# A change to a kernel

A Trainium2 kernel in Tile for eight cores. Each change is traced through the code before it is run; then its result is given, and at the end why.

## The inputs

From the reference program:

~~~python
D_MODEL = 1024
BATCH = 1
SEQ = 4096
DEPTH = 1
D_MIX = D_MODEL
D_POOL = D_MIX // 2
D_MLSTM = D_MIX - D_POOL
POOL_WINDOWS = (2, 4, 8, 16)
N_POOL_GROUPS = len(POOL_WINDOWS)
POOL_GROUP_DIM = D_POOL // N_POOL_GROUPS
N_HEADS = 4
HEAD_DIM = D_MLSTM // N_HEADS
CONV_WIDTH = 4
CHUNK = 128
EPS = 1e-6
OFF_U = 0
OFF_ZP = OFF_U + D_POOL
OFF_Q = OFF_ZP + D_POOL
OFF_K = OFF_Q + D_MLSTM
OFF_V = OFF_K + D_MLSTM
OFF_O = OFF_V + D_MLSTM
OFF_ZM = OFF_O + D_MLSTM
OFF_G = OFF_ZM + D_MLSTM
D_IN_PROJ = OFF_G + 2 * N_HEADS
kernel_name = "hymba_pool_mlstm_adaln_block"
_drawn_inputs = setup_float32
def setup_float32(seed: int = 0) -> dict:
    key = jax.random.key(0)
    ks = jax.random.split(key, 16)
    nrm = jax.random.normal
    f32 = jnp.float32
    x = nrm(ks[0], (BATCH, SEQ, D_MODEL), f32)
    c = nrm(ks[1], (BATCH, D_MODEL), f32)
    norm_g = 1.0 + 0.02 * nrm(ks[2], (DEPTH, D_MODEL), f32)
    w_ada = 0.5 * D_MODEL ** -0.5 * nrm(ks[3], (DEPTH, D_MODEL, 3 * D_MODEL), f32)
    b_ada = 0.01 * nrm(ks[4], (DEPTH, 3 * D_MODEL), f32)
    w_in = D_MODEL ** -0.5 * nrm(ks[5], (DEPTH, D_MODEL, D_IN_PROJ), f32)
    b_igate = 0.1 * nrm(ks[6], (DEPTH, N_HEADS), f32)
    b_fgate = jnp.linspace(3.0, 6.0, N_HEADS, dtype=f32)[None, :] + 0.1 * nrm(ks[7], (DEPTH, N_HEADS), f32)
    b_gates = jnp.concatenate([b_igate, b_fgate], axis=-1)
    conv_w = 0.5 * nrm(ks[8], (DEPTH, CONV_WIDTH, 2 * D_MLSTM), f32)
    conv_b = 0.02 * nrm(ks[9], (DEPTH, 2 * D_MLSTM), f32)
    w_pool = POOL_GROUP_DIM ** -0.5 * nrm(ks[10], (DEPTH, N_POOL_GROUPS, POOL_GROUP_DIM, POOL_GROUP_DIM), f32)
    ls_pool = 1.0 + 0.1 * nrm(ks[11], (DEPTH, D_POOL), f32)
    mh_norm_g = 1.0 + 0.02 * nrm(ks[12], (DEPTH, D_MLSTM), f32)
    w_out = D_MIX ** -0.5 * nrm(ks[13], (DEPTH, D_MIX, D_MODEL), f32)
    final_g = 1.0 + 0.02 * nrm(ks[14], (D_MODEL,), f32)
    return {"x": x, "c": c, "norm_g": norm_g, "w_ada": w_ada, "b_ada": b_ada,
            "w_in": w_in, "b_gates": b_gates, "conv_w": conv_w, "conv_b": conv_b,
            "w_pool": w_pool, "ls_pool": ls_pool, "mh_norm_g": mh_norm_g,
            "w_out": w_out, "final_g": final_g}
def setup_float32(seed=0):
    import zlib
    import numpy as np
    out = dict(_drawn_inputs(seed))
    spreads = {}
    factors = {'norm_g': 8.0,
     'b_ada': 8.0,
     'conv_b': 64.0,
     'ls_pool': 3.945,
     'mh_norm_g': 64.0,
     'final_g': 8.827,
     'conv_w': 3.968}
    for name, (base, spread) in spreads.items():
        noise = np.random.default_rng([zlib.crc32(name.encode()), seed]).standard_normal(out[name].shape)
        drawn = base * np.exp(spread * noise) if base else spread * noise
        out[name] = __import__('jax').numpy.asarray(drawn.astype(out[name].dtype))
    for name, factor in factors.items():
        out[name] = (out[name] * factor).astype(out[name].dtype)
    return out
def setup_inputs():
    return {k: jnp.asarray(v).astype(jnp.bfloat16) for k, v in setup_float32(0).items()}
~~~

## The kernel

This version passes the check below.

~~~python
import numpy as np
import ml_dtypes
import concourse.bass as bass
from concourse import mybir
F32 = mybir.dt.float32
BF = mybir.dt.bfloat16
AF = mybir.ActivationFunctionType
ALU = mybir.AluOpType
GROUPS = [list(range(8))]
D = 1024
NT = 256
HALO = 16
NH = NT + HALO
EPS = 1e-6
KAPPA = 0.25 / float(np.sqrt(128.0))
OFF = {"u": 0, "zp": 512, "q": 1024, "k": 1536, "v": 2048, "o": 2560, "zm": 3072, "g": 3584}
C_FLAG, C_INV, C_MA, C_OA, C_OB, C_MB, C_N = 0, 1, 65, 73, 89, 105, 121
def input_shard_spec():
    ax = ("core_a", "core_b", "hbm")
    return {"w_ada": (None, None, ax), "b_ada": (None, ax)}
def _core_table():
    t = np.zeros((8, 128, C_N), np.float32)
    for r in range(8):
        t[r, :, C_FLAG] = 0.0 if r == 0 else 1.0
        for g in range(4):
            w = 2 ** (g + 1)
            pos = np.arange(1, 17) if r == 0 else np.full(16, 100)
            t[r, :, C_INV + 16 * g:C_INV + 16 * (g + 1)] = 1.0 / np.minimum(pos, w)
        t[r, :, C_MA:C_MA + r] = 1.0
        t[r, :, C_OA + r] = 1.0
        t[r, :, C_OB + 8 + r] = 1.0
        t[r, :, C_MB:C_MB + 8 + r] = 1.0
    return t
def kernel(tc, ins, outs):
    nc = tc.nc
    from contextlib import ExitStack
    with ExitStack() as st:
        cst = st.enter_context(tc.tile_pool(name="cst", bufs=1))
        wk = st.enter_context(tc.tile_pool(name="wk", bufs=2))
        psum = st.enter_context(tc.tile_pool(name="ps", bufs=1, space=bass.MemoryType.PSUM))
        _body(tc, nc, ins, outs, cst, wk, psum, st)
def _body(tc, nc, ins, outs, cst, wk, psum, st):
    setup_cm = tc.tile_pool(name='setup', bufs=1)
    stp = setup_cm.__enter__()
    pid = nc.sync.partition_id()
    x, out = ins["x"], outs[0]
    identb_d = nc.inline_tensor(np.eye(128, dtype=ml_dtypes.bfloat16), name="identb")
    identf_d = nc.inline_tensor(np.eye(128, dtype=np.float32), name="identf")
    sel = np.zeros((128, 4, 128), np.float32)
    for h in range(4):
        for q in (0, 32, 64):
            sel[q + h, h, :] = -1.0
    sel_d = nc.inline_tensor(sel.astype(ml_dtypes.bfloat16), name="selneg")
    self32 = np.zeros((4, 4, 128), np.float32)
    for h in range(4):
        self32[h, h, :] = 1.0
    self_d = nc.inline_tensor(self32, name="self32")
    gsel = np.zeros((8, 3, 128), np.float32)
    for i in range(3):
        gsel[5 + i, i, :] = 1.0
    gsel_d = nc.inline_tensor(gsel.astype(ml_dtypes.bfloat16), name="gsel")
    cm = np.where(np.arange(128)[None, :] >= np.arange(128)[:, None], 0.0, -1e30)
    cm_d = nc.inline_tensor(cm.astype(ml_dtypes.bfloat16), name="cmask")
    ct_d = nc.inline_tensor(_core_table(), name="coretab")
    prm_r = stp.tile([64, 128], BF, name="prm_r")
    nc.sync.dma_start(out=prm_r[0:8, :], in_=ins["c"][0, :].rearrange("(k p) -> k p", p=128))
    wada = stp.tile([128, 8, 384], BF, name="wada")
    nc.sync.dma_start(out=wada[:], in_=ins["w_ada"][0].rearrange("(k p) c -> p k c", p=128))
    identb = cst.tile([128, 128], BF, name="identb_s")
    nc.scalar.dma_start(out=identb[:], in_=identb_d[:])
    identf = stp.tile([128, 128], F32, name="identf_s")
    nc.scalar.dma_start(out=identf[:], in_=identf_d[:])
    bada = stp.tile([1, 384], BF, name="bada")
    nc.scalar.dma_start(out=bada[:], in_=ins["b_ada"][:, :])
    nc.gpsimd.dma_start(out=prm_r[8:16, :], in_=ins["norm_g"][0, :].rearrange("(k p) -> k p", p=128))
    nc.gpsimd.dma_start(out=prm_r[16:24, :], in_=ins["conv_b"][0, :].rearrange("(k p) -> k p", p=128))
    nc.gpsimd.dma_start(out=prm_r[24:28, :], in_=ins["ls_pool"][0, :].rearrange("(k p) -> k p", p=128))
    nc.gpsimd.dma_start(out=prm_r[28:32, :], in_=ins["mh_norm_g"][0, :].rearrange("(k p) -> k p", p=128))
    nc.gpsimd.dma_start(out=prm_r[32:64, :], in_=ins["conv_w"][0].rearrange("j (k p) -> (j k) p", p=128))
    xt = cst.tile([128, 4, D], BF, name="xt")
    xh = stp.tile([32, D], BF, name="xh")
    for p in range(2):
        nc.sync.dma_start(
            out=xt[:, 2 * p:2 * p + 2, :],
            in_=x[0, bass.ds(pid * NT + 2048 * p, NT), :].rearrange("(t q) d -> q t d", q=128))
    nc.sync.dma_start(out=xh[0:16, :], in_=x[0, bass.ds((pid * NT + 4096 - HALO) % 4096, HALO), :])
    nc.sync.dma_start(out=xh[16:32, :], in_=x[0, bass.ds(pid * NT + 2048 - HALO, HALO), :])
    ct = cst.tile([128, C_N], F32, name="ct")
    nc.sync.dma_start(out=ct[:], in_=ct_d[bass.ds(pid, 1), :, :].rearrange("o p c -> p (o c)"))
    win = {}
    wv = ins["w_in"][0].rearrange("(k p) c -> p k c", p=128)
    wg = stp.tile([128, 8, 8], BF, name="w_g")
    nc.sync.dma_start(out=wg[:], in_=wv[:, :, OFF["g"]:OFF["g"] + 8])
    for nm in ("k", "v", "q", "u", "zp", "zm", "o"):
        win[nm] = cst.tile([128, 8, 512], BF, name=f"w_{nm}")
        nc.sync.dma_start(out=win[nm][:], in_=wv[:, :, OFF[nm]:OFF[nm] + 512])
    wo = cst.tile([128, 8, D], BF, name="wo")
    nc.sync.dma_start(out=wo[:], in_=ins["w_out"][0].rearrange("(k p) c -> p k c", p=128))
    wpool = cst.tile([128, 4, 128], BF, name="wpool")
    nc.gpsimd.dma_start(out=wpool[:], in_=ins["w_pool"][0].rearrange("g c d -> c g d"))
    selneg = cst.tile([128, 4, 128], BF, name="selneg_s")
    nc.gpsimd.dma_start(out=selneg[:], in_=sel_d[:])
    self_s = stp.tile([4, 4, 128], F32, name="self_s")
    nc.gpsimd.dma_start(out=self_s[:], in_=self_d[:])
    gsel_s = stp.tile([8, 3, 128], BF, name="gsel_s")
    nc.gpsimd.dma_start(out=gsel_s[:], in_=gsel_d[:])
    bg = stp.tile([4, 2], BF, name="bg")
    nc.gpsimd.dma_start(out=bg[:, 0:1], in_=ins["b_gates"][0, 0:4].unsqueeze(1))
    nc.gpsimd.dma_start(out=bg[:, 1:2], in_=ins["b_gates"][0, 4:8].unsqueeze(1))
    cmask = cst.tile([128, 128], BF, name="cmask_s")
    nc.gpsimd.dma_start(out=cmask[:], in_=cm_d[:])
    fgb = cst.tile([128, D], BF, name="fgb")
    nc.gpsimd.dma_start(out=fgb[:], in_=ins["final_g"][:].unsqueeze(0).to_broadcast([128, D]))
    lneps = cst.tile([128, 1], F32, name="lneps")
    nc.vector.memset(lneps[:], float(np.log(EPS)))
    mhalf = cst.tile([128, 8], F32, name="mhalf")
    nc.vector.memset(mhalf[:], -0.5)
    ones = stp.tile([4, NT], F32, name="ones")
    nc.vector.memset(ones[:], 1.0)
    def ps_pj(shape, dt=F32):
        return psum.tile(shape, dt, name="pj", tag="pj", bufs=3)
    def ps_tr(shape, dt=BF):
        return psum.tile(shape, dt, name="tr", tag="tr", bufs=1)
    def ps_sd(shape, dt=F32):
        return psum.tile(shape, dt, name="sd", tag="sd", bufs=2)
    def ps_nm(shape, dt=F32):
        return psum.tile(shape, dt, name="nm", tag="nm", bufs=2)
    mm = nc.tensor.matmul
    prm = cst.tile([128, 64], F32, name="prm")
    pt = ps_tr([128, 64])
    nc.tensor.transpose(pt[:, 0:8], prm_r[0:8, :], identb[0:8, 0:8])
    ccol = stp.tile([128, 8], F32, name="ccol")
    nc.vector.tensor_copy(ccol[:], pt[:, 0:8])
    tch = stp.tile([128, 8], F32, name="tch")
    nc.scalar.activation(tch[:], ccol[:], AF.Tanh, scale=0.5)
    nc.vector.tensor_scalar(out=tch[:], in0=tch[:], scalar1=0.5, scalar2=0.5, op0=ALU.mult, op1=ALU.add)
    scb = stp.tile([128, 8], BF, name="scb")
    nc.vector.tensor_mul(scb[:], tch[:], ccol[:])
    mps = ps_pj([1, 384])
    for k in range(8):
        mm(mps[:], scb[:, k:k + 1], wada[:, k, :], start=(k == 0), stop=(k == 7))
    modrow = stp.tile([1, 384], F32, name="modrow")
    nc.vector.tensor_add(modrow[:], mps[:], bada[:])
    modall = stp.tile([8, 384], F32, name="modall")
    with tc.collective(replica_groups=GROUPS, shared_outs=[modall[:]], sems=1) as cc:
        inc = cc.remote_dma_broadcast_einops(modall[:], modrow[:], remote_sem=cc.sems[0],
                                             repeat="R p c -> S (R p) c")
        cc.wait_inc(cc.sems[0], inc, acquire=[modall[:]])
    hT = stp.tile([128, 8, 2 * NH], BF, name="hT")
    junk = hT[:].rearrange("p k c -> p (k c)")[:, 0:D]
    ssx = stp.tile([128, 5], F32, name="ssx")
    nc.vector.memset(ssx[:], 1.0)
    for i in range(4):
        nc.scalar.activation(junk, xt[:, i, :], AF.Square, accum_out=ssx[:, i:i + 1])
    nc.scalar.activation(junk[0:32, :], xh[:], AF.Square, accum_out=ssx[0:32, 4:5])
    rsx = cst.tile([128, 5], F32, name="rsx")
    nc.vector.tensor_scalar(out=ssx[:], in0=ssx[:], scalar1=1.0 / D, scalar2=EPS, op0=ALU.mult, op1=ALU.add)
    nc.gpsimd.tensor_tensor(out=rsx[:], in0=ssx[:], in1=mhalf[:, 0:5], op=ALU.pow)
    xn = stp.tile([128, 4, D], BF, name="xn")
    xnh = xh
    for i in range(4):
        nc.vector.tensor_scalar(out=xn[:, i, :], in0=xt[:, i, :], scalar1=rsx[:, i:i + 1], scalar2=None, op0=ALU.mult)
    nc.vector.tensor_scalar(out=xnh[:], in0=xh[:], scalar1=rsx[0:32, 4:5], scalar2=None, op0=ALU.mult)
    pt2 = ps_tr([128, 64])
    nc.tensor.transpose(pt2[:], prm_r[:], identb[0:64, 0:64])
    nc.vector.tensor_copy(prm[:], pt2[:])
    for k in range(8):
        tp = ps_tr([128, 2, NH])
        nc.tensor.transpose(tp[:, :, 0:HALO], xnh[:, k * 128:(k + 1) * 128], identb[0:32, 0:32])
        for i in range(4):
            c0 = HALO + (i % 2) * 128
            nc.tensor.transpose(tp[:, i // 2, c0:c0 + 128], xn[:, i, k * 128:(k + 1) * 128], identb[:])
        if k % 2 == 0:
            nc.vector.tensor_copy(hT[:, k, :], tp[:].rearrange("p a c -> p (a c)"))
        else:
            nc.scalar.copy(hT[:, k, :], tp[:].rearrange("p a c -> p (a c)"))
    mtp = ps_pj([128, 3, 8])
    for j in range(3):
        nc.tensor.transpose(mtp[:, j, :], modall[:, j * 128:(j + 1) * 128], identf[0:8, 0:8])
    modc = cst.tile([128, 8, 3], F32, name="modc")
    nc.vector.tensor_copy(modc[:], mtp[:].rearrange("p j r -> p r j"))
    mcf = modc[:].rearrange("p r j -> p (r j)")
    s1 = cst.tile([128, 8], F32, name="s1")
    nc.vector.scalar_tensor_tensor(out=s1[:], in0=mcf[:, 8:16], scalar=1.0, in1=prm[:, 8:16], op0=ALU.add, op1=ALU.mult)
    hM = cst.tile([128, 8, 2 * NH], BF, name="hM")
    for k in range(8):
        nc.vector.tensor_scalar(out=hM[:, k, :], in0=hT[:, k, :], scalar1=s1[:, k:k + 1], scalar2=mcf[:, k:k + 1],
                                op0=ALU.mult, op1=ALU.add)
        nc.vector.tensor_scalar(out=hM[:, k, 0:HALO], in0=hM[:, k, 0:HALO], scalar1=ct[:, C_FLAG:C_FLAG + 1],
                                scalar2=None, op0=ALU.mult)
    hMp = hM[:].rearrange("p k (a c) -> p k a c", a=2)
    modb = stp.tile([8, 384], BF, name="modb")
    nc.vector.tensor_copy(modb[:], modall[:])
    gateb = stp.tile([128, D], BF, name="gateb")
    pos = 0
    for i, (c0, c1) in enumerate(((128, 384), (0, 384), (0, 384))):
        gp = ps_pj([128, 384])
        mm(gp[:, 0:c1 - c0], gsel_s[:, i, :], modb[:, c0:c1], start=True, stop=True)
        nc.scalar.copy(gateb[:, pos:pos + c1 - c0], gp[:, 0:c1 - c0])
        pos += c1 - c0
    gi = ps_sd([4, 2, NT])
    gf = ps_sd([4, 2, NT])
    for k in range(8):
        mm(gi[:], wg[:, k, 0:4], hMp[:, k, :, HALO:NH], start=(k == 0), stop=(k == 7))
    for k in range(8):
        mm(gf[:], wg[:, k, 4:8], hMp[:, k, :, HALO:NH], start=(k == 0), stop=(k == 7))
    bgf = stp.tile([4, 2], F32, name="bgf")
    nc.vector.tensor_copy(bgf[:], bg[:])
    ab = stp.tile([4, 2, NT], F32, name="ab")
    nc.scalar.activation(ab[:], gf[:], AF.Abs, bias=bgf[:, 1:2])
    nc.scalar.activation(ab[:], ab[:], AF.Exp, scale=-1.0)
    nc.scalar.activation(ab[:], ab[:], AF.Ln, bias=1.0)
    lf = stp.tile([4, 2, NT], F32, name="lf")
    nc.vector.tensor_scalar(out=lf[:], in0=gf[:], scalar1=bgf[:, 1:2], scalar2=0.0, op0=ALU.add, op1=ALU.min)
    nc.vector.tensor_sub(lf[:], lf[:], ab[:])
    bc = ab
    rows = stp.tile([96, 2, NT], F32, name="rows")
    nc.gpsimd.memset(rows[:], 0.0)
    av = rows[0:4]
    gl = stp.tile([4, 2, NT], F32, name="gl")
    for p in range(2):
        nc.vector.tensor_tensor_scan(bc[:, p, :], ones[:], lf[:, p, :], 0.0, ALU.mult, ALU.add)
    nc.vector.scalar_tensor_tensor(out=av, in0=gi[:], scalar=bgf[:, 0:1], in1=bc[:], op0=ALU.add, op1=ALU.subtract)
    for p in range(2):
        nc.vector.tensor_tensor_scan(gl[:, p, :], ones[:], av[:, p, :], -1e30, ALU.mult, ALU.max)
    gs = stp.tile([4, 2, 2], F32, name="gs")
    nc.vector.tensor_copy(gs[:, :, 0:1], bc[:, :, NT - 1:NT])
    nc.vector.tensor_copy(gs[:, :, 1:2], gl[:, :, NT - 1:NT])
    ga = stp.tile([4, 8, 4], F32, name="ga")
    with tc.collective(replica_groups=GROUPS, shared_outs=[ga[:]], sems=1) as cc:
        inc = cc.remote_dma_broadcast_einops(ga[:], gs[:].rearrange("h p b -> h (p b)"), remote_sem=cc.sems[0],
                                             repeat="R p c -> S p R c")
        cc.wait_inc(cc.sems[0], inc, acquire=[ga[:]])
    gv = ga[:].rearrange("h r (p b) -> h p r b", b=2)
    Bv = stp.tile([4, 16], F32, name="Bv")
    nc.vector.tensor_copy(Bv[:].rearrange("h (p r) -> h p r", p=2), gv[:, :, :, 0])
    cB = stp.tile([4, 16], F32, name="cB")
    nc.vector.tensor_tensor_scan(cB[:], ones[:, 0:16], Bv[:], 0.0, ALU.mult, ALU.add)
    cBx = stp.tile([4, 16], F32, name="cBx")
    nc.vector.tensor_sub(cBx[:], cB[:], Bv[:])
    X = stp.tile([4, 16], F32, name="X")
    nc.vector.tensor_tensor(out=X[:].rearrange("h (p r) -> h p r", p=2), in0=gv[:, :, :, 1],
                            in1=cBx[:].rearrange("h (p r) -> h p r", p=2), op=ALU.subtract)
    Mx = stp.tile([4, 17], F32, name="Mx")
    nc.vector.memset(Mx[:], 0.0)
    nc.vector.tensor_tensor_scan(Mx[:, 1:17], ones[:, 0:16], X[:], 0.0, ALU.mult, ALU.max)
    own = stp.tile([4, 4], F32, name="own")
    tmp16 = stp.tile([4, 16], F32, name="tmp16")
    for i, (src, oh) in enumerate(((Mx, C_OA), (Mx, C_OB), (cBx, C_OA), (cBx, C_OB))):
        nc.vector.tensor_mul(tmp16[:], src[:, 0:16], ct[0:4, oh:oh + 16])
        nc.vector.reduce_sum(own[:, i:i + 1], tmp16[:], axis=mybir.AxisListType.X)
    cf = stp.tile([4, 26], F32, name="cf")
    nc.vector.tensor_add(cf[:, 24:26], own[:, 0:2], own[:, 2:4])
    nc.vector.tensor_scalar(out=cf[:, 0:8], in0=X[:, 0:8], scalar1=own[:, 0:1], scalar2=0.0, op0=ALU.subtract, op1=ALU.min)
    nc.vector.tensor_scalar(out=cf[:, 8:24], in0=X[:], scalar1=own[:, 1:2], scalar2=0.0, op0=ALU.subtract, op1=ALU.min)
    nc.scalar.activation(cf[:, 0:24], cf[:, 0:24], AF.Exp)
    nc.vector.tensor_mul(cf[:, 0:8], cf[:, 0:8], ct[0:4, C_MA:C_MA + 8])
    nc.vector.tensor_mul(cf[:, 8:24], cf[:, 8:24], ct[0:4, C_MB:C_MB + 16])
    cfp = ps_pj([128, 4, 26])
    for h in range(4):
        mm(cfp[:, h, :], self_s[:, h, :], cf[:], start=True, stop=True)
    cfb = cst.tile([128, 4, 26], F32, name="cfb")
    nc.vector.tensor_copy(cfb[:], cfp[:])
    g3 = cst.tile([96, 2, NT], BF, name="g3")
    nc.gpsimd.memset(g3[:], 0.0)
    gg = gl
    res = lf
    for p in range(2):
        nc.vector.tensor_scalar(out=rows[32:36, p, :], in0=av[:, p, :], scalar1=gl[:, p, NT - 1:NT], scalar2=None, op0=ALU.subtract)
    for p in range(2):
        nc.vector.tensor_scalar(out=gg[:, p, :], in0=gl[:, p, :], scalar1=cf[:, 24 + p:25 + p], scalar2=None, op0=ALU.max)
    nc.vector.tensor_add(rows[64:68], bc[:], gg[:])
    nc.vector.tensor_copy(g3[0:4], gg[:])
    nc.vector.tensor_sub(res[:], gg[:], g3[0:4])
    g3m = stp.tile([4, 2, NT], BF, name="g3m")
    nc.vector.tensor_copy(g3m[:], res[:])
    nc.vector.tensor_copy(g3[32:36], g3m[:])
    nc.vector.tensor_sub(g3[64:68], res[:], g3m[:])
    cols = cst.tile([128, 4, 96], F32, name="cols")
    for i in range(4):
        cp = ps_pj([128, 96])
        nc.tensor.transpose(cp[:], rows[:, i // 2, (i % 2) * 128:(i % 2 + 1) * 128], identf[0:96, 0:96])
        nc.vector.tensor_copy(cols[:, i, :], cp[:])
    wse = cst.tile([128, 4, 4], F32, name="wse")
    nc.scalar.activation(wse[:], cols[:, :, 32:36], AF.Exp)
    e3 = cst.tile([128, 4, 4], F32, name="e3")
    nc.vector.tensor_scalar(out=e3[:], in0=cols[:, :, 64:68], scalar1=-43.0, scalar2=None, op0=ALU.max)
    nc.scalar.activation(e3[:], e3[:], AF.Exp, scale=-2.0, bias=lneps[:])
    sc = cst.tile([128, 8], F32, name="sc")
    nc.vector.tensor_scalar(out=sc[:, 0:4], in0=prm[:, 24:28], scalar1=0.5, scalar2=None, op0=ALU.mult)
    nc.vector.tensor_scalar(out=sc[:, 4:8], in0=prm[:, 28:32], scalar1=0.25, scalar2=None, op0=ALU.mult)
    def proj_ch(nm, b, p, full=True):
        ps = ps_pj([128, NH])
        lo = 0 if full else HALO
        for k in range(8):
            mm(ps[:, lo:NH], win[nm][:, k, b * 128:(b + 1) * 128], hMp[:, k, p, lo:NH], start=(k == 0), stop=(k == 7))
        return ps
    def proj_tok(nm, tt, p):
        ps = ps_pj([128, 512])
        for k in range(8):
            mm(ps[:], hMp[:, k, p, HALO + tt * 128:HALO + (tt + 1) * 128], win[nm][:, k, :], start=(k == 0), stop=(k == 7))
        return ps
    def conv_silu(ps, cb, dst):
        acc = wk.tile([128, NT], F32, name="cacc", tag="cacc", bufs=3)
        nc.scalar.activation(acc[:], ps[:, HALO:NH], AF.Identity, scale=prm[:, 32 + 24 + cb:33 + 24 + cb], bias=prm[:, 16 + cb:17 + cb])
        for j in (2, 1, 0):
            nc.vector.scalar_tensor_tensor(out=acc[:], in0=ps[:, HALO - 3 + j:NH - 3 + j], scalar=prm[:, 32 + 8 * j + cb:33 + 8 * j + cb],
                                           in1=acc[:], op0=ALU.mult, op1=ALU.add)
        th = wk.tile([128, NT], BF, name="cth", tag="cth", bufs=2)
        nc.scalar.activation(th[:], acc[:], AF.Tanh, scale=0.5)
        nc.vector.scalar_tensor_tensor(out=dst, in0=th[:], scalar=1.0, in1=acc[:], op0=ALU.add, op1=ALU.mult)
    wog = wo
    for k in range(8):
        for n in range(2):
            sl = slice(n * 512, (n + 1) * 512)
            nc.gpsimd.tensor_tensor(out=wo[:, k, sl], in0=wo[:, k, sl], in1=gateb[:, sl], op=ALU.mult)
    setup_cm.__exit__(None, None, None)
    late = st.enter_context(tc.tile_pool(name="late", bufs=1))
    PP = [cst, late]
    S = [dict() for _ in range(2)]
    slots = [PP[p].tile([128, 8, 516], BF, name=f"slots{p}") for p in range(2)]
    def stage_kv(p):
        s = S[p]
        s["kT"] = cst.tile([128, 4, NT], BF, name="kT")
        s["qT"] = PP[p].tile([128, 4, NT], BF, name=f"qT{p}")
        s["v1"] = PP[p].tile([128, 2, 4, 130], BF, name=f"v1{p}")
        s["vw"] = cst.tile([128, 2, 4, 130], BF, name="vw")
        nc.gpsimd.memset(s["v1"][:, :, :, 128:130], 1.0)
        for b in range(4):
            conv_silu(proj_ch("k", b, p), 4 + b, s["kT"][:, b, :])
        for tt in range(2):
            ps = proj_tok("v", tt, p)
            nc.scalar.copy(s["v1"][:, tt, :, 0:128], ps[:].rearrange("p (h v) -> p h v", h=4))
            for h in range(4):
                nc.vector.tensor_scalar(out=s["vw"][:, tt, h, :], in0=s["v1"][:, tt, h, :],
                                        scalar1=wse[:, 2 * p + tt, h:h + 1], scalar2=None, op0=ALU.mult)
    def stage_q(p):
        for b in range(4):
            conv_silu(proj_ch("q", b, p), b, S[p]["qT"][:, b, :])
    def stage_state(p):
        s = S[p]
        kt = wk.tile([128, 2, 4, 128], BF, name="ktok", tag="ktok", bufs=1)
        for tt in range(2):
            tp = ps_tr([128, 4, 128])
            for h in range(4):
                nc.tensor.transpose(tp[:, h, :], s["kT"][:, h, tt * 128:(tt + 1) * 128], identb[:])
            nc.scalar.copy(kt[:, tt], tp[:])
        cs = cst.tile([128, 4, 129], BF, name="cs")
        for hp in range(2):
            ps = ps_nm([128, 2, 129])
            for hh in range(2):
                h = 2 * hp + hh
                for tt in range(2):
                    mm(ps[:, hh, :], kt[:, tt, h, :], s["vw"][:, tt, h, 0:129], start=(tt == 0), stop=(tt == 1))
            nc.scalar.copy(cs[:, 2 * hp:2 * hp + 2, :], ps[:])
        with tc.collective(replica_groups=GROUPS, shared_outs=[slots[p][:]], sems=1) as cc:
            inc = cc.remote_dma_broadcast_einops(slots[p][:], cs[:].rearrange("p h v -> p (h v)"), remote_sem=cc.sems[0],
                                                 repeat="R p c -> S p R c")
            cc.wait_inc(cc.sems[0], inc, acquire=[slots[p][:]])
    def stage_pool(p):
        s = S[p]
        s["mixT"] = PP[p].tile([128, 8, NT], BF, name=f"mixT{p}")
        for g in range(4):
            pu = proj_ch("u", g, p)
            u = wk.tile([128, NH], F32, name="u", tag="u", bufs=2)
            nc.scalar.copy(u[:], pu[:, 0:NH])
            cur, lo = u, 0
            for lev in range(g + 1):
                sh = 1 << lev
                nxt = wk.tile([128, NH], F32, name="ul", tag="ul", bufs=3)
                nlo = lo + sh
                nc.gpsimd.tensor_tensor(out=nxt[:, nlo:NH], in0=cur[:, nlo:NH], in1=cur[:, nlo - sh:NH - sh], op=ALU.add)
                cur, lo = nxt, nlo
            pl = wk.tile([128, NT], BF, name="pl", tag="pl", bufs=2)
            iw = 1.0 / (2 << g)
            nc.vector.scalar_tensor_tensor(out=pl[:], in0=cur[:, HALO:NH], scalar=iw, in1=u[:, HALO:NH], op0=ALU.mult, op1=ALU.subtract)
            if p == 0:
                t16 = wk.tile([128, 16], F32, name="t16")
                nc.vector.tensor_mul(t16[:], cur[:, HALO:HALO + 16], ct[:, C_INV + 16 * g:C_INV + 16 * (g + 1)])
                nc.vector.tensor_sub(pl[:, 0:16], t16[:], u[:, HALO:HALO + 16])
            pz = proj_ch("zp", g, p, full=False)
            th = wk.tile([128, NT], BF, name="zth", tag="zth", bufs=2)
            nc.scalar.activation(th[:], pz[:, HALO:NH], AF.Tanh, scale=0.5)
            zs = wk.tile([128, NT], BF, name="zs", tag="zs", bufs=2)
            nc.vector.scalar_tensor_tensor(out=zs[:], in0=th[:], scalar=1.0, in1=pz[:, HALO:NH], op0=ALU.add, op1=ALU.mult)
            py = ps_sd([128, NT])
            mm(py[:], wpool[:, g, :], pl[:], start=True, stop=True)
            nc.vector.scalar_tensor_tensor(out=s["mixT"][:, g, :], in0=py[:], scalar=sc[:, g:g + 1], in1=zs[:], op0=ALU.mult, op1=ALU.mult)
    def stage_oz(p):
        s = S[p]
        s["og"] = PP[p].tile([128, 2, 512], BF, name=f"og{p}")
        for tt in range(2):
            pz = proj_tok("zm", tt, p)
            th = wk.tile([128, 512], BF, name="oth", tag="oth", bufs=2)
            nc.scalar.activation(th[:], pz[:], AF.Tanh, scale=0.5)
            t1 = wk.tile([128, 512], BF, name="ot1", tag="ot1", bufs=2)
            nc.vector.scalar_tensor_tensor(out=t1[:], in0=th[:], scalar=1.0, in1=pz[:], op0=ALU.add, op1=ALU.mult)
            po = proj_tok("o", tt, p)
            th2 = wk.tile([128, 512], BF, name="oth", tag="oth", bufs=2)
            nc.scalar.activation(th2[:], po[:], AF.Tanh, scale=0.5)
            nc.vector.scalar_tensor_tensor(out=s["og"][:, tt, :], in0=th2[:], scalar=1.0, in1=t1[:], op0=ALU.add, op1=ALU.mult)
    def stage_scores(p):
        s = S[p]
        s["P"] = PP[p].tile([128, 4, 384], BF, name=f"P{p}")
        s["qt"] = PP[p].tile([128, 4, NT], BF, name=f"qt{p}")
        for h in range(4):
            dp = ps_sd([128, 4, 128])
            mm(dp[:].rearrange("p (a b) c -> p a b c", b=2), selneg[0:96, h, :],
               g3[:, p, :].rearrange("k (a c) -> k a c", a=2).unsqueeze(2).to_broadcast([96, 2, 2, 128]), start=True, stop=False)
            mm(dp[:].rearrange("p (a b) c -> p a b c", b=2)[:, :, 1, :], identb[:],
               cmask[:].unsqueeze(1).to_broadcast([128, 2, 128]), start=False, stop=True)
            E = wk.tile([128, 384], BF, name="E", tag="E", bufs=2)
            nc.scalar.activation(E[:, 0:256], dp[:, 1:3, :].rearrange("p a c -> p (a c)"), AF.Exp, bias=cols[:, 2 * p, h:h + 1])
            nc.scalar.activation(E[:, 256:384], dp[:, 3, :], AF.Exp, bias=cols[:, 2 * p + 1, h:h + 1])
            E2 = wk.tile([128, NT], BF, name="E2", tag="E2", bufs=2)
            nc.scalar.activation(E2[:].rearrange("p (a c) -> p a c", a=2), dp[:].rearrange("p (a b) c -> p a b c", b=2)[:, :, 0, :],
                                 AF.Exp, bias=cfb[:, h, 24 + p:25 + p])
            sp = ps_sd([128, 384])
            mm(sp[:, 0:256], s["kT"][:, h, 0:128], s["qT"][:, h, :], start=True, stop=True)
            mm(sp[:, 256:384], s["kT"][:, h, 128:256], s["qT"][:, h, 128:256], start=True, stop=True)
            nc.vector.scalar_tensor_tensor(out=s["P"][:, h, :], in0=sp[:], scalar=KAPPA, in1=E[:, 0:384], op0=ALU.mult, op1=ALU.mult)
            nc.vector.scalar_tensor_tensor(out=s["qt"][:, h, :], in0=s["qT"][:, h, :], scalar=KAPPA, in1=E2[:], op0=ALU.mult, op1=ALU.mult)
    def stage_combine(p):
        s = S[p]
        acc = cst.tile([128, 4, 129], F32, name="caccs")
        cin = PP[p].tile([128, 4, 129], BF, name=f"cin{p}")
        lst = [(0, r, r) for r in range(7)] if p == 0 else [(0, r, 8 + r) for r in range(8)] + [(1, r, 16 + r) for r in range(7)]
        for h in range(4):
            for n, (sp, r, ci) in enumerate(lst):
                src = slots[sp][:, r, h * 129:(h + 1) * 129]
                last = n == len(lst) - 1
                dst = cin[:, h, :] if last else acc[:, h, :]
                if n == 0:
                    nc.vector.tensor_scalar(out=dst, in0=src, scalar1=cfb[:, h, ci:ci + 1], scalar2=None, op0=ALU.mult)
                else:
                    nc.vector.scalar_tensor_tensor(out=dst, in0=src, scalar=cfb[:, h, ci:ci + 1], in1=acc[:, h, :], op0=ALU.mult, op1=ALU.add)
        s["cin"] = cin
    gather = [late.tile([128, 8, D], BF, name="gat")] * 2
    outv = out[0].rearrange("(p r t q) d -> p t q r d", p=2, r=8, t=2, q=128)
    def stage_out(p):
        s = S[p]
        for tt in range(2):
            mp = wk.tile([128, 4, 128], BF, name="mp", tag="mp", bufs=2)
            ssq = wk.tile([128, 4], F32, name="ssq")
            dd = wk.tile([128, 4], F32, name="dd")
            nps = []
            for hp in range(2):
                ps = ps_nm([128, 2, 129])
                nps.append(ps)
                for hh in range(2):
                    h = 2 * hp + hh
                    blk = [(0, tt * 128)] if tt == 0 else [(0, 128), (1, 256)]
                    for n, (sb, c0) in enumerate(blk):
                        mm(ps[:, hh, :], s["P"][:, h, c0:c0 + 128], s["v1"][:, sb, h, 0:129], start=(n == 0), stop=False)
                    mm(ps[:, hh, :], s["qt"][:, h, tt * 128:(tt + 1) * 128], s["cin"][:, h, :], start=False, stop=True)
                    jk = wk.tile([128, 128], BF, name="jk")
                    nc.scalar.activation(jk[:], ps[:, hh, 0:128], AF.Square, accum_out=ssq[:, h:h + 1])
                nc.scalar.activation(dd[:, 2 * hp:2 * hp + 2], ps[:, :, 128], AF.Square, scale=EPS ** 0.5)
            nc.vector.tensor_max(dd[:], dd[:], e3[:, 2 * p + tt, :])
            nc.vector.tensor_scalar(out=ssq[:], in0=ssq[:], scalar1=1.0 / 128, scalar2=1e-36, op0=ALU.mult, op1=ALU.add)
            nc.vector.tensor_add(ssq[:], ssq[:], dd[:])
            rs = wk.tile([128, 4], F32, name="rs")
            nc.gpsimd.tensor_tensor(out=rs[:], in0=ssq[:], in1=mhalf[:, 0:4], op=ALU.pow)
            for h in range(4):
                nc.vector.scalar_tensor_tensor(out=mp[:, h, :], in0=nps[h // 2][:, h % 2, 0:128], scalar=rs[:, h:h + 1],
                                               in1=s["og"][:, tt, h * 128:(h + 1) * 128], op0=ALU.mult, op1=ALU.mult)
            tp = ps_tr([128, 4, 128])
            for h in range(4):
                nc.tensor.transpose(tp[:, h, :], mp[:, h, :], identb[:])
            for h in range(4):
                nc.scalar.activation(s["mixT"][:, 4 + h, tt * 128:(tt + 1) * 128], tp[:, h, :], AF.Copy, scale=sc[:, 4 + h:5 + h])
            i = 2 * p + tt
            y = wk.tile([128, D], F32, name="y", tag="y", bufs=1)
            for n in range(2):
                ps = ps_pj([128, 512])
                for ch in range(8):
                    mm(ps[:], s["mixT"][:, ch, tt * 128:(tt + 1) * 128], wog[:, ch, n * 512:(n + 1) * 512], start=(ch == 0), stop=(ch == 7))
                nc.vector.tensor_add(y[:, n * 512:(n + 1) * 512], ps[:], xt[:, i, n * 512:(n + 1) * 512])
            yss = wk.tile([128, 1], F32, name="yss")
            jk2 = wk.tile([128, D], BF, name="jk2", bufs=1)
            nc.scalar.activation(jk2[:], y[:], AF.Square, accum_out=yss[:])
            nc.vector.tensor_scalar(out=yss[:], in0=yss[:], scalar1=1.0 / D, scalar2=EPS, op0=ALU.mult, op1=ALU.add)
            yr = wk.tile([128, 1], F32, name="yr")
            nc.gpsimd.tensor_tensor(out=yr[:], in0=yss[:], in1=mhalf[:, 0:1], op=ALU.pow)
            yo = wk.tile([128, D], BF, name="yo", tag="yo", bufs=2)
            nc.vector.scalar_tensor_tensor(out=yo[:], in0=y[:], scalar=yr[:], in1=fgb[:], op0=ALU.mult, op1=ALU.mult)
            gt = gather[tt]
            with tc.collective(replica_groups=GROUPS, shared_outs=[gt[:]], sems=1) as cc:
                inc = cc.remote_dma_broadcast_einops(gt[:], yo[:], remote_sem=cc.sems[0], repeat="R p c -> S p R c")
                cc.wait_inc(cc.sems[0], inc, acquire=[gt[:]])
            nc.sync.dma_start(out=outv[p, tt], in_=gt[:])
    stage_kv(0)
    stage_state(0)
    stage_q(0)
    stage_scores(0)
    stage_pool(0)
    stage_oz(0)
    stage_kv(1)
    stage_state(1)
    stage_combine(0)
    stage_out(0)
    stage_q(1)
    stage_scores(1)
    stage_pool(1)
    stage_oz(1)
    stage_combine(1)
    stage_out(1)
~~~

## The check

Each version is built for the chip and then run in the instruction-level simulator with its race detector on. The run must end, and the outputs must be finite and agree with the reference within bounds. A version can fail by a data race, a semaphore race, a deadlock, NaN or inf, wrong values, a read of memory that it has not written, or a refusal by the build. The simulator fills memory that was never written with NaN and refuses most reads of bytes that still belong to an earlier tile. Tile gives a tile its slot at its first write; tiles of one tag take their slots in the order in which the code first writes them, while other ready work may be reordered; a deadlock over slots is found when the kernel is built.

## Change 1, to the kernel above

~~~diff
--- before.py
+++ after.py
@@ -2,6 +2,7 @@
 import ml_dtypes
 import concourse.bass as bass
 from concourse import mybir
+from concourse.replica_groups import get_cc_xor_peer_info
 F32 = mybir.dt.float32
 BF = mybir.dt.bfloat16
 AF = mybir.ActivationFunctionType
@@ -437,6 +438,22 @@
         s["cin"] = cin
     gather = [late.tile([128, 8, D], BF, name="gat")] * 2
     outv = out[0].rearrange("(p r t q) d -> p t q r d", p=2, r=8, t=2, q=128)
+    ARM_ENG = [mybir.EngineType.Pool, mybir.EngineType.SP]
+    arrive = sum(bin(get_cc_xor_peer_info(r, r).peer_dma_mask).count("1") for r in range(1, 8))
+    def send_out(p, tt, yo):
+        gt = gather[tt]
+        with tc.collective(replica_groups=GROUPS, shared_outs=[gt[:]], sems=1) as cc:
+            cc.wait_entry_barrier(synchronizes=[gt[:]])
+            for arm in tc.SwitchCoreId(ARM_ENG, n=128):
+                r = arm.logical % 8
+                if r == 0:
+                    cc.wait_inc(cc.sems[0], arrive, acquire=[gt[:]])
+                    nc.sync.dma_start(out=outv[p, tt][:, 0], in_=yo[:])
+                    nc.sync.dma_start(out=outv[p, tt][:, 1:8], in_=gt[:, 1:8, :])
+                else:
+                    pr = get_cc_xor_peer_info(arm.logical, r)
+                    cc.remote_dma(gt[:, r, :], yo[:], remote_sem=cc.sems[0], pid=pr.peer_pid,
+                                  routing_id=pr.peer_routing_id, dma_engine_mask=pr.peer_dma_mask)
     def stage_out(p):
         s = S[p]
         for tt in range(2):
@@ -484,11 +501,7 @@
             nc.gpsimd.tensor_tensor(out=yr[:], in0=yss[:], in1=mhalf[:, 0:1], op=ALU.pow)
             yo = wk.tile([128, D], BF, name="yo", tag="yo", bufs=2)
             nc.vector.scalar_tensor_tensor(out=yo[:], in0=y[:], scalar=yr[:], in1=fgb[:], op0=ALU.mult, op1=ALU.mult)
-            gt = gather[tt]
-            with tc.collective(replica_groups=GROUPS, shared_outs=[gt[:]], sems=1) as cc:
-                inc = cc.remote_dma_broadcast_einops(gt[:], yo[:], remote_sem=cc.sems[0], repeat="R p c -> S p R c")
-                cc.wait_inc(cc.sems[0], inc, acquire=[gt[:]])
-            nc.sync.dma_start(out=outv[p, tt], in_=gt[:])
+            send_out(p, tt, yo)
     stage_kv(0)
     stage_state(0)
     stage_q(0)
~~~

### Trace

1. Hunks.
 - Hunk 1 imports `get_cc_xor_peer_info`.
 - Hunk 2 adds `ARM_ENG`, `arrive` and `send_out`. These touch the single tile `gat` ([128, 8, 1024] BF, held by `gather[0]` and `gather[1]`), `yo` (tag "yo", bufs=2), one collective semaphore per call, and `outv`.
 - Hunk 3 replaces the all-to-all broadcast and the full output DMA with `send_out(p, tt, yo)`. No PSUM tile, pool or tag is added.

2. Import and `arrive`. For r = 1..7 the call `get_cc_xor_peer_info(r, r)` has logical core r and xor distance r. The peer is r ^ r = 0: 1^1, 4^4 and 7^7 all give 0. `arrive` is therefore the sum, over the seven senders, of the set bits in the mask each sender uses toward core 0.

3. Do the senders use those same masks? The sending arm calls `get_cc_xor_peer_info(arm.logical, r)` with `r = arm.logical % 8`. Arms 1, 4 and 7 make exactly the calls counted in `arrive`. Arm 12 has r = 4 and peer 12 ^ 4 = 8, the first core of its own group of eight. Whether arm 12's mask has the same popcount as arm 4's is in an unprinted helper, but the eight cores that run are one `GROUPS` entry, 0..7.

4. Does the increment count match? The Trainium skill's DMA page says that each participating engine's last descriptor is a strongly ordered +1, landing after that engine's data, and that a multi-engine transfer is complete only at the full count. Counting set bits of `dma_engine_mask` fits one +1 per engine. If `remote_dma` instead posted a fixed 16 per transfer, `arrive` could be wrong. The implementation is left out, and no printed line contradicts the popcount. Waiting for the sum over all seven senders means no sender's part can be missing, since each posts only its own popcount.

5. Senders, by hand. Core 1 writes `gt[:, 1, :]` on core 0 from `yo[:]`: [128, 1024] BF on both sides. Core 4 writes slot 4 and core 7 slot 7. Each slot is 2048 bytes per partition, so the seven destinations are disjoint. No two DMAs touch the same bytes, and `remote_dma` is a DMA from SBUF to SBUF, which has the required access.

6. Receiver, by hand. Core 0 runs `cc.wait_inc(cc.sems[0], arrive, acquire=[gt[:]])`, then two `nc.sync.dma_start` calls. The first stores `yo[:]` to `outv[p, tt][:, 0]`, both [128, 1024]. The second stores `gt[:, 1:8, :]` to `outv[p, tt][:, 1:8]`, both [128, 7, 1024]. Slot 0 of `gat` is never written now: is it read? The store starts at index 1, so no. The acquire names slot 0 too, but moves no data.

7. Token order. `outv` splits tokens as p·2048 + r·256 + t·128 + q, and `xt` is loaded from `pid * NT + 2048 * p`. Core r's `yo` for (p, tt) therefore belongs at index r. For p=0, tt=0, r=4 the tokens are 1024..1151; for p=1, tt=1, r=7 they are 3968..4095. The rows in slot r are the right ones.

8. Reuse of `gat`. There are four calls: (0,0), (0,1), (1,0), (1,1), all on one tile. Can core 1 at call 2 overwrite slot 1 while core 0's output DMA of call 1 still reads it? `cc.wait_entry_barrier(synchronizes=[gt[:]])` stands before the switch and names the whole tile. Core 0's arrival, with `shared_outs=[gt[:]]`, carries the dependency on its earlier reads of `gt`, and senders pass only after core 0 has arrived. The order rests on completion as tracked for the tile, not on SP queue order, which the DMA page says would not suffice.

9. First use of `gat`. It is in `late`, opened after `setup_cm.__exit__`, so it may lie over setup bytes such as `hT` or `xn`. A remote write must not land while core 0 still reads those. The same barrier, with `shared_outs=[gt[:]]`, is the slot's first claim on core 0 and precedes every sender's DMA.

10. Semaphore reuse. Could a call-2 increment satisfy core 0's call-1 wait? A sender's call-2 increment follows the call-2 barrier, which needs core 0. Core 0's signal needs its call-1 read of `gt`, which follows the call-1 wait. So the counts cannot mix, on a shared or a fresh semaphore. On cores 1..7 nobody increments and nobody waits.

11. Deadlock. Core 0 waits for seven senders, and each sender waits only for the barrier. All eight cores reach the barrier before branching, so no cycle appears. Core 0's wait does not hold up a sender of the same call. Earlier collectives (`slots`) precede in the same trace order on every core.

12. `yo` reuse. Call 3 writes the slot of call 1. On a sender the read of `yo` is the remote DMA. Beyond local tracking, the call-2 barrier needs core 0 to have released `gt`, hence all call-1 arrivals, so call 1's source has been fully read before call 2's send. Whether call 3's vector write of `yo` waits for that rests on Tile's tracking of `yo` in the switch, whose accesses name `yo[:]`.

13. Engines. The arms use `nc.sync` and collective instructions, and `ARM_ENG` lists Pool and SP. No compute instruction is issued inside the arms. Pool's `rs` and `yr` powers lie outside. If `remote_dma` were issued elsewhere the build would object; the listing of exactly these two engines suggests the matching pair, though the line that decides is left out.

14. Output on cores 1..7. Formerly every core stored the full `out`; now only r == 0 stores, with all 4096 tokens covered: 4 calls × 8 slots × 128 = 4096. If every core's copy were compared, cores 1..7 would present unwritten memory, NaN. The check as printed says only that the outputs must agree, without saying whose copy. The choice of core 0 as the one full writer is consistent throughout the code.

15. Weighing. Addresses, slots, tokens, barrier and counts agree. The riskiest new access is the remote write of `gt[:, r, :]` into core 0's single tile, closed by `cc.wait_entry_barrier(synchronizes=[gt[:]])` and the wait on `arrive`. What remains is the unwritten `out` on seven cores (E), and after it the unseen switch and increment rules (D or H). The forecast is a pass, with moderate confidence.

Verdict before the run: it passes the check (chance of passing: 63 in 100).

### Result

The version failed with a semaphore race.

~~~text
concourse.bass_interp.WorkerRaceCondition: Worker process crashed during simulation: 1 (exit code 1), 2 (exit code 1), 3 (exit code 1), 5 (exit code 1), 6 (exit code 1), 7 (exit code 1), 8 (exit code 1)
Worker 1 raised bass_rust.SemaphoreRace: Pool (I-1131) waits for semaphore $255 monotonic_255 >= 80, which can be met by core 6 (I-1129) (incremented it to 66), core 5 (I-1129) (incremented it to 68), core 1 (I-1129) (incremented it to 70), core 7 (I-1129) (incremented it to 72), core 4 (I-1129) (incremented it to 74), core 0 (I-1129) (incremented it to 76), core 2 (I-1129) (incremented it to 78), core 3 (I-1129) (incremented it to 80) and also by core 0 (I-1129) (incremented it to 76), core 2 (I-1129) (incremented it to 78), core 3 (I-1129) (incremented it to 80), core 5 (I-1367) (incremented [cut]
(The other workers' errors are in this exception's `raised`, and on stderr.)
~~~

## Trying a fix

The message names the count behind `cc.wait_entry_barrier`: eight cores adding 2 each make 16 per collective, so 80 closes the fifth one, the first `send_out`. On worker 1 the wait of I-1131 can be met by I-1129 of all eight cores, or with I-1367 of core 5, likely its signal for the next call; the list is cut there. The removed all-to-all broadcast let a core go on only after receiving from every core, each past its own wait. Now `cc.wait_inc` stands only in the arm `r == 0`, so a sender receives nothing and may signal again while a peer's wait is open. A repair must hold each sender until all have passed. Core 0 knows that once `arrive` is met, so an answer from it suffices, and the one-core gather stays.

~~~diff
--- before.py
+++ after.py
@@ -443,5 +443,5 @@
     def send_out(p, tt, yo):
         gt = gather[tt]
-        with tc.collective(replica_groups=GROUPS, shared_outs=[gt[:]], sems=1) as cc:
+        with tc.collective(replica_groups=GROUPS, shared_outs=[gt[:]], sems=2) as cc:
             cc.wait_entry_barrier(synchronizes=[gt[:]])
             for arm in tc.SwitchCoreId(ARM_ENG, n=128):
@@ -451,8 +451,15 @@
                     nc.sync.dma_start(out=outv[p, tt][:, 0], in_=yo[:])
                     nc.sync.dma_start(out=outv[p, tt][:, 1:8], in_=gt[:, 1:8, :])
+                    for xr in range(1, 8):
+                        pa = get_cc_xor_peer_info(arm.logical, xr)
+                        cc.remote_dma(gt[:, 0, 0:64], gt[:, xr, 0:64], remote_sem=cc.sems[1], pid=pa.peer_pid,
+                                      routing_id=pa.peer_routing_id, dma_engine_mask=pa.peer_dma_mask)
                 else:
                     pr = get_cc_xor_peer_info(arm.logical, r)
                     cc.remote_dma(gt[:, r, :], yo[:], remote_sem=cc.sems[0], pid=pr.peer_pid,
                                   routing_id=pr.peer_routing_id, dma_engine_mask=pr.peer_dma_mask)
+                    back = bin(get_cc_xor_peer_info(arm.logical ^ r, r).peer_dma_mask).count("1")
+                    cc.wait_inc(cc.sems[1], back, acquire=[gt[:]])
+                    nc.sync.dma_start(out=gt[:, 1, 0:64], in_=gt[:, 0, 0:64])
     def stage_out(p):
         s = S[p]
~~~

Core 0's answers read `gt`, so they follow all seven arrivals, each sent after its sender's barrier wait. A sender's next signal must follow its read of slot 0, which waits for the answer. The answers use `cc.sems[1]`, so no core mixes them with arrivals, and no tile is added. The risks are the unseen rules for a send after `cc.wait_inc`, for two slots padded at the join, and for the local copy inside an arm. A pass is somewhat likelier than not. Chance of passing: 60 in 100.

The patched version passed the check.

The run confirms that an answer from core 0, read before the next signal, orders the barriers; the patched version was not run on a chip. The patch puts in the order that the detector asks for and keeps the gather; whether a chip needs that order was not tested. It gives up a sender's freedom to run ahead and adds seven answers from core 0 and one local copy on each of the seven senders per call. No run tested the copy into slot 1 alone; that the next signal waits for its read was a guess at left-out lines. "A repair must hold each sender" is too strong: following the counted increments would do.

## Why change 1 failed

The rule is the detector's: another core's increment that a `>=` wait did not count must be ordered after that wait or after the increments that it counted. It reports a remote increment that nothing orders, whether it lands before or after the wait. In the passing kernel every core awaited the full count of the all-to-all broadcast, and so its next signal came behind every peer's send.

On a chip only the checker objects, as the printed lines suggest: core 5 signals again only after its own wait, when every core has already declared itself ready (not run).

The trace in hindsight. Step 10 stopped short: its argument holds for the data semaphore, but it left out the barrier's own. It asked about reuse of `cc.sems[0]` only and concluded "So the counts cannot mix, on a shared or a fresh semaphore". Steps 8, 9 and 11 lean on `cc.wait_entry_barrier(synchronizes=[gt[:]])` without counting its own signals. Step 15 repeats the miss when it says that barrier and counts agree.

Steps 6 and 11 treat core 0's `cc.wait_inc` as an executed wait. It only declares the count, and the `gt[:, 1:8, :]` store is what waits. The last sentence of step 10 is also too strong: the join pads the arms that announced nothing up to the largest announced count, and the end of the kernel waits for every announced count. Step 14's worry about `out` being written by core 0 alone is not a fault: the patched version stores it the same way.

To carry over. When an all-to-all broadcast becomes a gather to one core, check what now separates one entry barrier's signals from the next on the cores that receive nothing, and count the barrier's own semaphore as well as the data's.
